# A change to a kernel

A Trainium2 kernel in raw Bass. Each change is traced through the code before it is run; then its result is given, and at the end why.

## The inputs

From the reference program:

~~~python
D_MODEL = 1024
BATCH = 1
SEQ = 256
DEPTH = 2
N_MIXERS = 2
D_PLE = 256
D_FF = 2816
RMS_EPS = 1e-6
SSD_EXPAND = 2
SSD_D_INNER = SSD_EXPAND * D_MODEL
SSD_HEAD_DIM = 64
SSD_HEADS = SSD_D_INNER // SSD_HEAD_DIM
SSD_GROUPS = 8
SSD_D_STATE = 128
SSD_CONV = 5
SSD_CHUNK = 128
SSD_BC = SSD_GROUPS * SSD_D_STATE
SSD_CONV_DIM = SSD_D_INNER + 4 * SSD_BC
SSD_IN_DIM = SSD_D_INNER + SSD_CONV_DIM + 2 * SSD_HEADS
GRID_W = 64
NA_HEAD_DIM = 64
NA_HEADS = D_MODEL // NA_HEAD_DIM
NA_WIN_ROWS = 8
NA_WIN_COLS = 16
NA_QBLOCK_COLS = 16
NA_KBLOCK_COLS = NA_QBLOCK_COLS + NA_WIN_COLS
NA_RPB_ROWS = 2 * NA_WIN_ROWS - 1
NA_RPB_COLS = 2 * NA_WIN_COLS - 1
N_SSD_LAYERS = (DEPTH + 1) // 2
N_NA_LAYERS = DEPTH // 2
DEPTH_2 = 1
HEAD_DIM = 64
N_HEADS_SB = 8
N_HEADS_FOX = 8
N_HEADS_MOBA = 8
BRANCH_WIDTH = 8 * HEAD_DIM
N_BRANCH = 3
D_FF_2 = 4 * D_MODEL
Q_BLOCK = 128
MOBA_BLOCK = 256
MOBA_TOPK = 3
MOBA_Q_CHUNK = 32
NEG_INF = -1e30
FORGET_BIAS_INIT = 2.0
def setup_inputs(seed=0):
    out = dict(first_inputs(seed))
    for name, value in second_inputs(seed + 1).items():
        if name != "x":
            out[name + "_2"] = value
    return out
def setup_inputs(seed=0):
    import zlib
    import numpy as np
    out = dict(_drawn_inputs(seed))
    spreads = {}
    factors = {'ffn1_norm': 4.668,
     'ffn2_norm': 7.13,
     'ple_norm': 27.648,
     'ple_post_norm': 21.557,
     'ssd_d': 7.285,
     'ssd_norm': 4.05,
     'na_q_norm': 24.889,
     'na_k_norm': 28.426,
     'na_rpb': 64.0,
     'norm_mix_2': 7.272,
     'norm_mlp_2': 17.704,
     'norm_final_2': 7.432,
     'b_forget_2': 2.8}
    for name, (base, spread) in spreads.items():
        noise = np.random.default_rng([zlib.crc32(name.encode()), seed]).standard_normal(out[name].shape)
        drawn = base * np.exp(spread * noise) if base else spread * noise
        out[name] = __import__('jax').numpy.asarray(drawn.astype(out[name].dtype))
    for name, factor in factors.items():
        out[name] = (out[name] * factor).astype(out[name].dtype)
    return out
~~~

## The kernel

This version passes the check below. Parts that the changes do not touch are left out, as marked.

~~~python
from contextlib import ExitStack
import numpy as np
import concourse.bass as bass
from concourse import mybir
F32 = mybir.dt.float32
F32R = mybir.dt.float32r
ALU = mybir.AluOpType
ACT = mybir.ActivationFunctionType
AX = mybir.AxisListType.X
P = 128
D = 1024
EPS = 1e-6
BIG = 1e30
NRAW, NSPL = 4, 3
# ... lines 15 to 21 left out
C_HALF = C_NEG + 1
NCST = C_HALF + 2
NORMS = ["ffn1_norm", "mix_norm", "ffn2_norm", "ple_norm"]
PR_N = 0
PR_MIX2, PR_MLP2 = 64, 72
# ... lines 27 to 53 left out
class Queue:
    def __init__(self, name):
        self.name, self.items, self.count = name, [], 0
    def __call__(self, fn, *waits, inc=True):
        self.items.append((fn, [w for w in waits if w is not None], inc))
# ... lines 59 to 61 left out
    def emit(self, eng, sems):
        met = {}
        for fn, waits, inc in self.items:
# ... lines 65 to 69 left out
            if inc:
                done.then_inc(sems[self.name], 1)
def program(nc, dr, mem, banks, order):
    T, V, A, G = Queue("T"), Queue("V"), Queue("A"), Queue("G")
    S, AD = Queue("S"), A
    sems_used = {}
    found = []
    def mm(out, lhsT, rhs, *w, start, stop, inc=False, skip=False):
        return T(lambda: nc.tensor.matmul(out, lhsT, rhs, start=start, stop=stop, skip_group_check=skip), *w, inc=inc)
    def tr(out, in_, *w, inc=False):
        return T(lambda: nc.tensor.transpose(out, in_, ident), *w, inc=inc)
    def act(out, in_, func, *w, **kw):
        return A(lambda: nc.scalar.activation(out, in_, func, **kw), *w)
    def tt(q, out, a, b, op, *w):
        e = nc.vector if q is V else nc.gpsimd
        return q(lambda: e.tensor_tensor(out, a, b, op), *w)
    def ts(q, out, a, s1, s2, op0, op1, *w):
        e = nc.vector if q is V else nc.gpsimd
        if op1 is None:
            return q(lambda: e.tensor_scalar(out, a, s1, None, op0), *w)
        return q(lambda: e.tensor_scalar(out, a, s1, s2, op0, op1), *w)
    def stt(out, a, s, b, op0, op1, *w):
        return V(lambda: nc.vector.scalar_tensor_tensor(out, a, s, b, op0, op1), *w)
    def f(x):
        return x.bitcast(F32)
    def dma(q, name, out, in_, *w):
        e = nc.sync if q is S else nc.scalar if q is A else nc.gpsimd
        sems_used[name] = sems_used.get(name, 0) + 16
        q(lambda: e.dma_start(out, in_).then_inc(dr["sems"][name], 16), *w, inc=False)
        return (name, sems_used[name])
    cst, prm, hwb = mem["cst"], mem["prm"], mem["hwb"]
    h, st = mem["h"], mem["st"]
    hThi, hTlo = mem["hThi"], mem["hTlo"]
# ... lines 103 to 106 left out
    half = cst[:, C_HALF:C_HALF + 2]
    U, LO = cst[:, C_U:C_U + P], cst[:, C_LO:C_LO + P]
    SU, SL, NLO = cst[:, C_SU:C_SU + P], cst[:, C_SL:C_SL + P], cst[:, C_NLO:C_NLO + P]
    bf = [[] for _ in range(8)]
    class Rot:
        def __init__(self, *ids):
            self.ids, self.i = ids, 0
        def get(self):
            b = self.ids[self.i % len(self.ids)]
            self.i += 1
# ... lines 117 to 128 stand in the diff
            self.landed, self.hi_t, self.lo_t, self.rel = {}, {}, {}, {}
            self.pool_lo = False
        def load(self, n):
            if order is None or n >= len(order):
                return
            pieces, a, b = order[n]
            slot = mem["raw"][:, n % NRAW, 0:a * b].rearrange("p (a b) -> p a b", a=a)
            w = [self.hi_t[n - NRAW], self.lo_t[n - NRAW]] if n >= NRAW else []
            c = 0
            for src in pieces:
# ... lines 139 to 150 left out
        def take(self, pieces, a, b):
            n = self.taken
            self.taken += 1
            if order is None:
                found.append((pieces, a, b))
                n = 0
                v = lambda m: mem[m][:, 0, 0:a * b].rearrange("p (a b) -> p a b", a=a)
                return n, v("whi"), v("wlo"), []
            while self.split_n < len(order) and self.split_n <= n + NSPL - 1:
                self.split(self.split_n)
                self.split_n += 1
            v = lambda m: mem[m][:, n % NSPL, 0:a * b].rearrange("p (a b) -> p a b", a=a)
            return n, v("whi"), v("wlo"), [self.hi_t[n], self.lo_t[n]]
        def done(self, n, tok):
            self.rel[n] = tok
    W = Stream()
    def wsrc(w, k0, nk, c0, nc_):
        return w[k0 * P:(k0 + nk) * P, c0:c0 + nc_].rearrange("(k p) c -> p k c", p=P)
    def featmajor(out, hi, lo, j, rhi, rlo, nk, *w, xw=None):
        for k in range(nk):
            wk = list(w) if k == 0 else []
            if xw is not None:
                wk += xw[k]
            mm(out, hi[:, k, j:j + P], rhi[:, k, :], *wk, start=k == 0, stop=False)
# ... lines 175 to 209 stand in the diff
        bank = banks[b]
        src = [bank[:, j * 256:j * 256 + 256] for j in range(2)]
        g = [prm[:, gcol + j:gcol + j + 1] for j in range(2)]
        for j in range(2):
            e1 = act(hi[:, k0 + j, :], src[j], ACT.Identity, *w, scale=g[j])
        toks = []
        for j in range(2):
            e2 = stt(lo[:, k0 + j, :], src[j], g[j], f(hi[:, k0 + j, :]), ALU.mult, ALU.subtract, e1)
            toks.append([e1, e2])
# ... lines 219 to 236 stand in the diff
    acc = [[banks[4 + 2 * t + c] for c in range(2)] for t in range(2)]
    accb = [[4 + 2 * t + c for c in range(2)] for t in range(2)]
    hT_free = [None]
# ... lines 240 to 256 stand in the diff
        for c in range(chunks + 1):
            if c < chunks:
                slot = nchunk[0] % 3
                nchunk[0] += 1
                pe = {}
                bs = [rot.get(), rot.get()]
                for half_ in range(2):
                    col = half_ * nf + c * 256 if gated else (c * 2 + half_) * 256
                    n, hi, lo, w = W.take([wsrc(w_up, 0, 8, col, 256)], 8, 256)
# ... lines 266 to 284 left out
                else:
                    for j in range(2):
                        b = bs[j]
                        e0 = act(fa[:, j, :], banks[b][:, :], ACT.Relu, pe[j, 1], fa_free.get(j))
# ... lines 289 to 292 left out
                        e2 = act(hi4, fa[:, j, :], ACT.Identity, e1, aT_free.get(("m", c % 2)))
                        e3 = tt(V, lo4, fa[:, j, :], f(hi4), ALU.subtract, e2, aT_free.get(("m", c % 2)))
                        fa_free[j] = e3
                        act_tok[c] += [[e2, e3]] * 2
            if c >= 1:
                p = c - 1
                wid = 1 if gated else 2
                for q in range(wid):
                    n, hi, lo, w = W.take([wsrc(w_down, (p * wid + q) * 2, 2, 0, D)], 2, D)
                    if gated:
                        sl = (nchunk[0] - (2 if c < chunks else 1)) % 3
                        xh, xl = aThi[:, sl, :, :], aTlo[:, sl, :, :]
# ... lines 305 to 337 stand in the diff
        outs = [[banks[4 + 2 * t + c] for c in range(2)] for t in range(2)]
        out = [[], []]
        for c in range(2):
# ... lines 341 to 353 stand in the diff
                out[t].append(e2)
        return out
    def ssd(h_tok):
        m = mem
        xs, gate, yThi, yTlo = m["xs"], m["gate"], m["yThi"], m["yTlo"]
        w_in, w_out = dr["ssd_w_in"][0], dr["ssd_w_out"][0]
        dtb, alog, dsk = rows[:, 0:64], rows[:, 64:128], rows[:, 128:160]
        dt, dta, cumk, dtmp = (m["dts"][:, i, :, :] for i in range(4))
        dkd, eoff, dtd, aexp = (m["dts2"][:, i, :] for i in range(4))
        xw = norm_T(h_tok, PR_N + 8 * 1, hT_free[0])
        rot = Rot(0, 1, 2, 3)
        gtok = {}
        for c in range(4):
            b2 = [rot.get(), rot.get()]
            for k in range(2):
                n, hi, lo, w = W.take([wsrc(w_in, 4 * k, 4, c * 512, 512)], 4, 512)
                fw = bf[b2[0]] + bf[b2[1]] if k == 0 else []
                last = tokmajor([[banks[b][:, :]] for b in b2], hi, lo, hThi, hTlo, 4 * k, 4, k == 0, k == 1, *w, *fw,
                                xw=xw[4 * k:4 * k + 4] if c == 0 else None)
                W.done(n, last)
            for t in range(2):
                e = act(gate[:, 2 * c:2 * c + 2, t, :], banks[b2[t]][:, :].rearrange("p (g c) -> p g c", g=2), ACT.Silu, last)
                bf[b2[t]] = [e]
                gtok[2 * c] = gtok[2 * c + 1] = e
        A(lambda: nc.scalar.preload_act_table_set("natural_log_exp_and_others"), inc=False)
        n, hi, lo, w = W.take([wsrc(w_in, 0, 8, 8192, 64)], 8, 64)
        b2 = [rot.get(), rot.get()]
# ... lines 381 to 391 stand in the diff
        b = rot.get()
        o = banks[b]
        mm(o[:, 0:32], U, dta[:, 0, 0:32], e, *bf[b], start=True, stop=True)
        mm(o[:, 32:64], LO, dta[:, 0, 32:64], start=True, stop=True)
        mm(o[:, 64:96], U, dta[:, 1, 0:32], start=True, stop=True)
        mm(o[:, 96:128], LO, dta[:, 1, 32:64], start=True, stop=True)
        mm(o[:, 128:160], SL, dta[:, 0, 0:32], start=True, stop=True)
        pe = mm(o[:, 160:192], SU, dta[:, 1, 32:64], start=True, stop=True, inc=True)
        ecum = V(lambda: nc.vector.tensor_copy(cumk, o[:, 0:128].rearrange("p (t c) -> p t c", t=2)), pe)
        e1 = act(dkd, o[:, 128:192], ACT.Exp, ecum)
        e2 = act(eoff[:, 0:32], o[:, 32:64], ACT.Exp, pe)
        eeo = act(eoff[:, 32:64], o[:, 64:96], ACT.Exp, pe)
        bf[b] = [eeo]
# ... lines 405 to 446 left out
        def x_silu():
            if convd:
                g, sl, ev = convd.pop()
                late.append((g, [act(cv[:, sl[j], :], cv[:, sl[j], :], ACT.Silu, ev[j]) for j in range(2)]))
        for g in range(8):
            n, hi, lo, w = W.take([wsrc(w_in, 0, 8, 2048 + g * 256, 256)], 8, 256)
            b = prot.get()
            for j in range(2):
                pe = featmajor(banks[b][:, j * 256:j * 256 + 256], hi, lo, j * P, hThi, hTlo, 8, *w, *(bf[b] if j == 0 else []))
            W.done(n, pe)
            x_silu()
            if len(late) == 2:
                x_rows(*late.pop(0))
# ... lines 460 to 466 stand in the diff
        etok, cbtok, wtok, ygtok = {}, {}, {}, {}
        units = [(t, d) for t in range(2) for d in range(2)]
        def project(g, d):
            base = 4096 + 2048 * d
            n, hi, lo, w = W.take([wsrc(w_in, 0, 8, base + g * P, P), wsrc(w_in, 0, 8, base + 1024 + g * P, P)], 8, 256)
            b = prot.get()
            for j in range(2):
                pe = featmajor(banks[b][:, j * 256:j * 256 + 256], hi, lo, j * P, hThi, hTlo, 8, *w, *(bf[b] if j == 0 else []))
            W.done(n, pe)
            hT_free[0] = pe
            def after():
                ev = conv(b, [16 + 16 * d + g, 24 + 16 * d + g], [2 * d, 2 * d + 1], pe, True)
                for j in range(2):
                    i = 2 * d + j
                    e1 = act(th[:, i, :], cv[:, i, :], ACT.Tanh, ev[j], th_free.get(i))
                    e2 = stt(bc[:, g % 2, i, :], th[:, i, :], 1.0, cv[:, i, :], ALU.add, ALU.mult, e1, free.get(("bc", g % 2)))
                    cv_free[i] = th_free[i] = e2
                    bctok[g, d] = e2
            return after
        def scaled_x(g):
            hs = lambda x: x.rearrange("p t (h c) -> p t h c", h=4)
            for d in range(2):
                dv = dt[:, :, 32 * d + 4 * g:32 * d + 4 * g + 4].unsqueeze(3).to_broadcast([P, 2, 4, 64])
                tt(G, hs(xd[:, g % 2, d, :, :]), hs(xs[:, g, :, :]), dv, ALU.mult, xtok[g], edt, free.get(("xd", g % 2)))
                dv2 = dtd[:, 32 * d + 4 * g:32 * d + 4 * g + 4].unsqueeze(2).to_broadcast([P, 4, 64])
                e = tt(G, xdd[:, g % 2, d, :].rearrange("p (h c) -> p h c", h=4),
# ... lines 493 to 499 stand in the diff
                for j in range(4):
                    hh = 32 * d + 4 * g + j
                    mm(banks[b][:, j * P:(j + 1) * P], dhi[:, t, hh:hh + 1].to_broadcast([P, P]), (Ur, LOr)[d],
                       edl, eur, *(bf[b] if j == 0 else []), start=True, stop=False)
                    pe = mm(banks[b][:, j * P:(j + 1) * P], dlo[:, t, hh:hh + 1].to_broadcast([P, P]), (Ur, LOr)[d],
                            start=False, stop=True, inc=j == 3)
# ... lines 506 to 535 left out
        def outputs(g):
            mm(banks[7][:, 256:512], cbo[:, 0:P], xdd[:, g % 2, 0, :], cbtok[g], xdtok[g], *bf[7], start=True, stop=True)
            pe7 = mm(banks[7][:, 0:256], cbo[:, P:2 * P], xdd[:, g % 2, 1, :], start=True, stop=True, inc=True)
            free["cbo"] = pe7
            first = True
            for t, d in units:
                for j in range(4):
                    w = (bf[6] if first else []) + ([wtok[t, d]] if j == 0 else [])
                    pey = mm(banks[6][:, t * 256 + j * 64:t * 256 + j * 64 + 64], Wt[:, t, d, j * P:(j + 1) * P],
                             xd[:, g % 2, d, t, j * 64:(j + 1) * 64], *w, start=first, stop=t == 1 and d == 1 and j == 3,
                             inc=j == 3 and t + d == 2, skip=True)
                    first = False
            free["W"] = free["xd", g % 2] = pey
            y2 = yt[:, g % 2, :, :].rearrange("p t c -> p (t c)")
# ... lines 550 to 572 stand in the diff
        x_silu()
        x_rows(*late.pop(0))
        x_rows(*late.pop(0))
        aft()
        scaled_x(0)
        project(0, 1)()
        decays(0)
        for g in range(8):
# ... lines 581 to 606 stand in the diff
        w_qkv, w_out = dr["na_w_qkv"][0], dr["na_w_out"][0]
        xw = norm_T(h_tok, PR_N + 8 * 5, hT_free[0])
        eq = ts(V, st[:, 32:33], prm[:, PR_QN:PR_QN + 1], 0.125, None, ALU.mult, None, pin)
        gains = [st[:, 32:33], prm[:, PR_KN:PR_KN + 1]]
        rot, trot = Rot(0, 1, 2, 3), Rot(4, 5, 6, 7)
        qfree, sqfree = {}, {}
# ... lines 613 to 615 left out
        def transposes(item):
            which, c, toks = item
# ... lines 618 to 667 left out
        rot = Rot(0, 1, 2, 3, 4, 5, 6, 7)
        oThi, oTlo = hThi, hTlo
        free = {}
        bmt = {}
        nam = cst[:, C_NA:C_NA + 64].unsqueeze(1).to_broadcast([P, 4, 64])
        def bias(hd):
            for t in range(2):
                base = tb[:, hd, :]
                ap = list(base.ap)
# ... lines 677 to 682 stand in the diff
            blk, p0 = hd // 2, 64 * (hd % 2)
            b = rot.get()
            for t in range(2):
                pe = mm(banks[b][:, t * 256:t * 256 + 256], qT[p0:p0 + 64, blk, t * P:(t + 1) * P], kT[p0:p0 + 64, blk, :],
                        ttok[0, blk], ttok[1, blk], *(bf[b] if t == 0 else []), start=True, stop=True, inc=t == 1)
            i = hd % 3
            e = tt(V, sr[:, i, :], banks[b][:, :], bm[:, i, :, :].rearrange("p t c -> p (t c)"), ALU.add, pe, bmt[hd], free.get(("sr", i)))
# ... lines 690 to 711 left out
        def stage3(hd):
# ... lines 713 to 720 left out
            if hd % 2:
                k = hd // 2
                e1 = act(oThi[:, k, :], banks[b][:, 0:256], ACT.Identity, pe, hT_free[0])
                e2 = tt(V, oTlo[:, k, :], banks[b][:, 0:256], f(oThi[:, k, :]), ALU.subtract, e1)
                bf[b] = [e1, e2]
                otok[k] = [e1, e2]
        otok = {}
        bias(0)
        bias(1)
        for i in range(18):
            if i < 16:
                if i + 2 < 16:
                    bias(i + 2)
                stage1(i)
            if 1 <= i < 17:
                stage2(i - 1)
            if i >= 2:
                stage3(i - 2)
        out = [[], []]
        for c in range(2):
            bs = [4 + 2 * t + c for t in range(2)]
# ... lines 742 to 756 stand in the diff
        lsg, cq, lt = m["lsg"], m["cq"], m["lt"]
        oT = m["oT"]
        w_in = dr["w_in_2"][0]
        xw = norm_T(h_tok, PR_MIX2, hT_free[0])
        rot = Rot(0, 1, 2, 3)
        qktok, vtok = {}, {}
        firstx = [xw]
        def qk_tile(col, which, half_):
            n, hi, lo, w = W.take([wsrc(w_in, 0, 8, col + half_ * 256, 256)], 8, 256)
# ... lines 766 to 770 left out
            e = act(qk[:, which, 2 * half_:2 * half_ + 2, :].rearrange("p a b -> p (a b)"), banks[b][:, :], ACT.Identity, pe,
                    scale=0.125 if which % 2 == 0 else 1.0)
            bf[b] = [e]
            qktok[which, 2 * half_] = qktok[which, 2 * half_ + 1] = e
        def v_tiles(col, br):
            b2 = [rot.get(), rot.get()]
            for k in range(2):
                n, hi, lo, w = W.take([wsrc(w_in, 4 * k, 4, col, 512)], 4, 512)
                fw = bf[b2[0]] + bf[b2[1]] if k == 0 else []
# ... lines 780 to 786 left out
        for br in range(3):
            for x in range(2):
                for half_ in range(2):
                    qk_tile(cols[br] + 512 * x, 2 * br + x, half_)
            v_tiles(cols[br] + 1024, br)
        n, hi, lo, w = W.take([wsrc(w_in, 0, 8, 3072, 8)], 8, 8)
        b2 = [rot.get(), rot.get()]
# ... lines 794 to 800 stand in the diff
        e = act(lt[:, :, :], lt[:, :, :], ACT.Exp, e, scale=-1.0)
        e = act(lt[:, :, :], lt[:, :, :], ACT.Ln, e, bias=one)
        elsg = stt(lsg[:, :, :], lsg[:, :, :], 0.0, lt[:, :, :], ALU.min, ALU.subtract, e)
        b = rot.get()
        mm(banks[b][:, 0:8], U, lsg[:, 0, :], elsg, *bf[b], start=True, stop=True)
        mm(banks[b][:, 8:16], U, lsg[:, 1, :], start=True, stop=False)
        pe = mm(banks[b][:, 8:16], one.to_broadcast([P, P]), lsg[:, 0, :], start=False, stop=True, inc=True)
        ecq = V(lambda: nc.vector.tensor_copy(cq[:, :, :], banks[b][:, 0:16].rearrange("p (t c) -> p t c", t=2)), pe)
        bf[b] = [ecq]
# ... lines 810 to 822 left out
        free, state = {}, {}
# ... lines 824 to 906 left out
        otok = {}
# ... lines 908 to 930 left out
        mixhi, mixlo, mix = m["mixhi"], m["mixlo"], m["mix"]
# ... lines 932 to 936 left out
        mtok, rel = {}, {}
        for br in range(3):
# ... lines 939 to 945 left out
            for c in range(2):
                n, hi, lo, w = W.take([wsrc(dr["w_branch_2"][0, br], 0, 4, c * 512, 512)], 4, 512)
                for q in range(4):
# ... lines 949 to 953 left out
                    if q % 2:
# ... lines 955 to 967 left out
                        if br == 2:
                            a1 = act(fl(mixhi[:, bk, :]), fl(mix[:, bk, :]), ACT.Identity, e)
                            a2 = tt(V, fl(mixlo[:, bk, :]), fl(mix[:, bk, :]), f(fl(mixhi[:, bk, :])), ALU.subtract, a1)
                            mtok[blk - 1, "s"] = mtok[blk, "s"] = [a1, a2]
                W.done(n, pe)
            rel[br] = pe
        hT_free[0] = pe
        out = [[], []]
        for c in range(2):
            bs = [4 + 2 * t + c for t in range(2)]
# ... lines 978 to 1014 stand in the diff
        fin = dma(S, "d_out", outd[:, t, :], xn[:, t, :], e)
    S(lambda: nc.sync.nop(), fin, inc=False)
    return dict(T=T, V=V, A=A, G=G, S=S), found
def layout(nc):
    at = [16512]
    mem = {}
    def put(name, shape, dt=F32, offset=None):
        size = int(np.prod(shape[1:])) * 4
        o = at[0] if offset is None else offset
        mem[name] = nc.alloc_sbuf_tensor_at(name, list(shape), dt, offset=o)
        if offset is None:
            at[0] += (size + 63) // 64 * 64
        return o + (size + 63) // 64 * 64
# ... lines 1028 to 1039 left out
    put("oT", [P, 12, 256], F32, a0)
    put("raw", [P, NRAW, TILE])
    put("whi", [P, NSPL, TILE], F32R)
    put("wlo", [P, NSPL, TILE], F32R)
    z = at[0]
    def phase(*items):
        o = z
        for name, shape, *dt in items:
            o = put(name, shape, dt[0] if dt else F32, o)
# ... lines 1049 to 1056 stand in the diff
    end = phase(("xs", [P, 8, 2, 256]), ("gate", [P, 8, 2, 256]), ("bc", [P, 2, 4, 256]), ("xd", [P, 2, 2, 2, 256]), ("xdd", [P, 2, 2, 256]),
          ("E", [P, 4, 512]), ("Wt", [P, 2, 2, 512]), ("cv", [P, 4, 256]), ("th", [P, 4, 256]))
    o = a0
    for name, shape in (("cbm", [P, 4, P]), ("cbo", [P, 256]), ("yt", [P, 2, 2, 256]), ("yt2", [P, 2, 256]), ("dts", [P, 4, 2, 64]), ("dts2", [P, 4, 64])):
        o = put(name, shape, F32, o)
    put("dhi", [P, 2, 64], F32R, end)
    put("dlo", [P, 2, 64], F32R, end + 512)
    put("tri", [P, 2, P], F32R, end + 1024)
    put("yThi", [P, 16, 256], F32R, z)
    put("yTlo", [P, 16, 256], F32R, z + 16384)
    phase(("qn", [P, 4, 512]), ("nv", [P, 2, D]), ("qT", [P, 8, 256]), ("kT", [P, 8, 256]), ("tb", [P, 16, 256]), ("bm", [P, 3, 2, 256]),
          ("sr", [P, 3, 512]), ("pt", [P, 2, 512]), ("sq", [P, 2, 512]))
    phase(("qk", [P, 6, 4, 256]), ("v3", [P, 3, 2, 512]), ("gts", [P, 24, 256]), ("s1", [P, 3, 384]), ("s2", [P, 2, 384]), ("ckm", [P, 2, 384]),
          ("lsg", [P, 2, 8]), ("cq", [P, 2, 8]), ("lt", [P, 2, 8]))
    phase(("mixhi", [P, 8, 256], F32R), ("mixlo", [P, 8, 256], F32R), ("mix", [P, 8, 256]))
    return mem
def build(nc, dr):
# ... lines 1074 to 1080 stand in the diff
        q, _ = program(nc, dr, mem, banks, order)
        block = ctx.enter_context(nc.Block())
        @block.sync
        def _(e):
            q["S"].emit(e, sems)
        @block.scalar
        def _(e):
            q["A"].emit(e, sems)
        @block.vector
        def _(e):
            q["V"].emit(e, sems)
        @block.gpsimd
        def _(e):
            q["G"].emit(e, sems)
        @block.tensor
        def _(e):
            q["T"].emit(e, sems)
# ... lines 1098 to 1107 left out
    prm = [columns(a[n][i]) for i in range(2) for n in NORMS]
# ... lines 1109 to 1117 left out
    dr, ins = {}, {}
    for name, v in arrays.items():
        ins["in_" + name] = v
        dr[name] = nc.dram_tensor("in_" + name, v.shape, F32, kind="ExternalInput").ap()
# ... lines 1122 to 1125 left out
~~~

## The check

Each version is built for the chip and then run in the instruction-level simulator with its race detector on. The run must end, and the outputs must be finite and agree with the reference within bounds. A version can fail by a data race, a semaphore race, a deadlock, NaN or inf, wrong values, a read of memory that it has not written, or a refusal by the build. The simulator fills memory that was never written with NaN and refuses most reads of bytes that still belong to an earlier tile.

## Change 1, to the kernel above

~~~diff
--- before.py
+++ after.py
@@ -117,12 +117,12 @@
             return b
     xin = dma(S, "d_x", h[:, :, :], dr["x"].rearrange("a (t p) d -> p (a t) d", p=P))
     cin = dma(A, "d_c", cst[:, :], dr["cst"])
-    dma(A, "d_p", prm[:, :], dr["prm"])
+    pin = dma(A, "d_p", prm[:, :], dr["prm"])
     rows = mem["rows"]
-    dma(A, "d_p", rows[:, 0:64], dr["ssd_dt_bias"].rearrange("a b c -> a (b c)").partition_broadcast(P))
-    dma(A, "d_p", rows[:, 64:128], dr["ssd_a_log"].rearrange("a b c -> a (b c)").partition_broadcast(P))
-    dma(A, "d_p", rows[:, 128:160], dr["ssd_d"].partition_broadcast(P))
-    pin = dma(A, "d_p", rows[:, 160:168], dr["b_forget_2"].partition_broadcast(P))
+    dma(A, "d_r", rows[:, 0:64], dr["ssd_dt_bias"].rearrange("a b c -> a (b c)").partition_broadcast(P))
+    dma(A, "d_r", rows[:, 64:128], dr["ssd_a_log"].rearrange("a b c -> a (b c)").partition_broadcast(P))
+    dma(A, "d_r", rows[:, 128:160], dr["ssd_d"].partition_broadcast(P))
+    rin = dma(A, "d_r", rows[:, 160:168], dr["b_forget_2"].partition_broadcast(P))
     class Stream:
         def __init__(self):
             self.taken = self.split_n = self.dma_n = 0
@@ -175,35 +175,39 @@
             mm(out, hi[:, k, j:j + P], rlo[:, k, :], start=False, stop=False)
             last = mm(out, lo[:, k, j:j + P], rhi[:, k, :], start=False, stop=k == nk - 1, inc=k == nk - 1)
         return last
-    def tokmajor(outs, hi, lo, xhi, xlo, k0, nk, first, final, *w, xw=None):
+    def tokmajor(outs, hi, lo, xhi, xlo, k0, nk, first, final, *w, xw=None, ends=None):
         last = None
-        for k in range(nk):
-            for t in range(2):
-                xh, xl = xhi[:, k0 + k, t * P:(t + 1) * P], xlo[:, k0 + k, t * P:(t + 1) * P]
-                nco = len(outs[t])
-                wid = [o.shape[1] for o in outs[t]]
-                off = [sum(wid[:i]) for i in range(nco)]
-                wk = list(w) if k == 0 and t == 0 else []
-                if xw is not None:
-                    wk += xw[k]
-                s0 = first and k == 0
-                s1 = final and k == nk - 1
-                for c in range(nco):
-                    mm(outs[t][c], xh, hi[:, k, off[c]:off[c] + wid[c]], *(wk if c == 0 else []), start=s0, stop=False)
-                for c in range(nco):
-                    mm(outs[t][c], xh, lo[:, k, off[c]:off[c] + wid[c]], start=False, stop=False)
-                for c in range(nco):
-                    e = k == nk - 1 and t == 1 and c == nco - 1
-                    last = mm(outs[t][c], xl, hi[:, k, off[c]:off[c] + wid[c]], start=False, stop=s1, inc=e)
+        order_kt = [(k, t) for k in range(nk) for t in range(2)] if ends is None else [(k, t) for t in range(2) for k in range(nk)]
+        for i, (k, t) in enumerate(order_kt):
+            xh, xl = xhi[:, k0 + k, t * P:(t + 1) * P], xlo[:, k0 + k, t * P:(t + 1) * P]
+            nco = len(outs[t])
+            wid = [o.shape[1] for o in outs[t]]
+            off = [sum(wid[:i]) for i in range(nco)]
+            wk = list(w) if i == 0 else []
+            if xw is not None:
+                wk += xw[k]
+            s0 = first and k == 0
+            s1 = final and k == nk - 1
+            for c in range(nco):
+                mm(outs[t][c], xh, hi[:, k, off[c]:off[c] + wid[c]], *(wk if c == 0 else []), start=s0, stop=False)
+            for c in range(nco):
+                mm(outs[t][c], xh, lo[:, k, off[c]:off[c] + wid[c]], start=False, stop=False)
+            for c in range(nco):
+                e = k == nk - 1 and (ends is not None or t == 1 and c == nco - 1)
+                last = mm(outs[t][c], xl, hi[:, k, off[c]:off[c] + wid[c]], start=False, stop=s1, inc=e)
+                if ends is not None and k == nk - 1:
+                    ends[t].append(last)
         return last
-    ss, ms, rs = st[:, 0:2], st[:, 2:4], st[:, 4:6]
+    ss, ms, rs = st[:, 0:4], st[:, 4:6], st[:, 6:8]
     xn = mem["xn"]
     xnfree = [None]
-    def rstd(h_tok, n_cols):
+    def rstd(h_tok):
         out = []
         for t in range(2):
-            a = act(xn[:, t, :], h[:, t, :], ACT.Square, *h_tok[t], xnfree[0], accum_out=ss[:, t:t + 1])
-            b = ts(V, ms[:, t:t + 1], ss[:, t:t + 1], 1.0 / n_cols, EPS, ALU.mult, ALU.add, a)
+            for c in range(2):
+                k = slice(c * 512, (c + 1) * 512)
+                a = act(xn[:, t, k], h[:, t, k], ACT.Square, h_tok[t][c], xnfree[0], scale=1.0 / 32, accum_out=ss[:, 2 * t + c:2 * t + c + 1])
+            b = ts(V, ms[:, t:t + 1], ss[:, 2 * t:2 * t + 1], ss[:, 2 * t + 1:2 * t + 2], EPS, ALU.add, ALU.add, a)
             out.append(tt(G, rs[:, t:t + 1], ms[:, t:t + 1], half[:, t:t + 1], ALU.pow, b, cin))
         return out
     def parts(b, hi, lo, k0, gcol, *w):
@@ -219,18 +223,21 @@
         bf[b] = [e2]
         return toks
     def norm_T(h_tok, gcol, hT_free):
-        r = rstd(h_tok, D)
-        x = [ts(V, xn[:, t, :], h[:, t, :], rs[:, t:t + 1], None, ALU.mult, None, r[t]) for t in range(2)]
+        r = rstd(h_tok)
+        bs = [0, 1, 2, 3]
+        last = {}
+        for t in range(2):
+            x = [ts(V, xn[:, t, c * 512:(c + 1) * 512], h[:, t, c * 512:(c + 1) * 512], rs[:, t:t + 1], None, ALU.mult, None, r[t])
+                 for c in range(2)]
+            for b in bs:
+                for j in range(2):
+                    k = 2 * b + j
+                    last[b] = tr(banks[b][:, j * 256 + t * P:j * 256 + t * P + P], xn[:, t, k * P:(k + 1) * P],
+                                 x[k // 4], cin, *(bf[b] if t + j == 0 else []), inc=t + j == 2)
         toks = []
-        rot = Rot(0, 1, 2, 3)
-        for k0 in range(0, 8, 2):
-            b = rot.get()
-            w = bf[b] + [x[1], cin]
-            for j in range(2):
-                for t in range(2):
-                    c = j * 256 + t * P
-                    last = tr(banks[b][:, c:c + P], xn[:, t, (k0 + j) * P:(k0 + j + 1) * P], *(w if t + j == 0 else []), inc=t + j == 2)
-            toks += parts(b, hThi, hTlo, k0, gcol + k0, last, pin, hT_free)
+        for b in bs:
+            toks += parts(b, hThi, hTlo, 2 * b, gcol + 2 * b, last[b], pin, hT_free)
+        last = last[3]
         xnfree[0] = last
         return toks
     ftmp, fa = mem["ftmp"], mem["fa"]
@@ -240,17 +247,19 @@
     aT_free = {}
     fa_free, ft_free = {}, {}
     nchunk = [0]
-    def residual(last, scalar, h_tok):
+    def residual(ends, scalar, h_tok, base=4, *w):
         out = [[], []]
         for t in range(2):
             for c in range(2):
-                e = stt(h[:, t, c * 512:(c + 1) * 512], acc[t][c][:, :], scalar[t] if isinstance(scalar, list) else scalar,
-                        h[:, t, c * 512:(c + 1) * 512], ALU.mult, ALU.add, last, *h_tok[t])
-                bf[accb[t][c]] = [e]
+                o, k = banks[base + 2 * t + c], slice(c * 512, (c + 1) * 512)
+                e = stt(h[:, t, k], o, scalar[t] if isinstance(scalar, list) else scalar, h[:, t, k], ALU.mult, ALU.add,
+                        ends[t][c], h_tok[t][c], *w)
+                bf[base + 2 * t + c] = [e]
                 out[t].append(e)
         return out
-    def ffn(h_tok, gcol, w_up, w_down, chunks, gated):
+    def ffn(h_tok, gcol, w_up, w_down, chunks, gated, after=None):
         xw = norm_T(h_tok, gcol, hT_free[0])
+        aft = after() if after else None
         rot = Rot(0, 1, 2, 3)
         act_tok = {}
         nf = w_down.shape[0]
@@ -305,33 +314,35 @@
                     else:
                         xh, xl = mem["a4hi"][:, p % 2, 2 * q:2 * q + 2, :], mem["a4lo"][:, p % 2, 2 * q:2 * q + 2, :]
                     fw = sum((bf[b] for bb in accb for b in bb), []) if p == 0 and q == 0 else []
-                    last = tokmajor(acc, hi, lo, xh, xl, 0, 2, p == 0 and q == 0, p == chunks - 1 and q == wid - 1,
-                                    *w, *fw, xw=act_tok[p][2 * q:2 * q + 2])
+                    fin_ = p == chunks - 1 and q == wid - 1
+                    ends = [[], []] if fin_ else None
+                    last = tokmajor(acc, hi, lo, xh, xl, 0, 2, p == 0 and q == 0, fin_, *w, *fw, xw=act_tok[p][2 * q:2 * q + 2], ends=ends)
                     W.done(n, last)
-                aT_free[sl if gated else ("m", p % 2)] = last
-        return residual(last, 0.5 if gated else 1.0, h_tok)
-    def ple_first(i, free):
-        pT, pThi, pTlo, pp, row = mem["pT"], mem["pThi"], mem["pTlo"], mem["pp"], mem["row"]
-        ld = dma(A, "d_pt", pT[:, :, :], dr["pT"][i], *free)
-        lr = dma(A, "d_row", row[:, :], dr["ple_post_norm"][i:i + 1, :].partition_broadcast(P), *free)
+                aT_free[sl if gated else ("m", p % 2)] = aT_free["last"] = last
+        return residual(ends, 0.5 if gated else 1.0, h_tok), aft
+    def ple_first(i, free, row_free, base):
+        pT, pThi, pTlo, pp, row = (mem[x] for x in (f"pT{i}", f"pThi{i}", f"pTlo{i}", "pp", "row"))
+        ld = dma(S, "d_pt", pT[:, :, :], dr["pT"][i], *free)
+        lr = dma(S, "d_row", row[:, :], dr["ple_post_norm"][i:i + 1, :].partition_broadcast(P), row_free)
         e1 = act(pThi[:, :, :], pT[:, :, :], ACT.Identity, ld, *free)
         e2 = tt(V, pTlo[:, :, :], pT[:, :, :], f(pThi[:, :, :]), ALU.subtract, e1, *free)
         n, hi, lo, w = W.take([wsrc(dr["ple_w_proj"][i], 0, 2, 0, D)], 2, D)
-        outs = [[banks[2 * t + c] for c in range(2)] for t in range(2)]
-        fw = bf[0] + bf[1] + bf[2] + bf[3]
-        last = tokmajor([[o[:, :] for o in r] for r in outs], hi, lo, pThi, pTlo, 0, 2, True, True, *w, *fw, e1, e2)
+        outs = [[banks[base + 2 * t + c] for c in range(2)] for t in range(2)]
+        fw = sum((bf[base + x] for x in range(4)), [])
+        last = tokmajor(outs, hi, lo, pThi, pTlo, 0, 2, True, True, *w, *fw, e1, e2)
         W.done(n, last)
-        sp, mp, rp = st[:, 8:12], st[:, 12:14], st[:, 14:16]
-        for t in range(2):
-            for c in range(2):
-                o = pp[:, t, c * 512:(c + 1) * 512]
-                a = act(o, outs[t][c][:, :], ACT.Square, last, *free, accum_out=sp[:, 2 * t + c:2 * t + c + 1])
-                b = tt(V, o, outs[t][c][:, :], row[:, c * 512:(c + 1) * 512], ALU.mult, a, lr)
-                bf[2 * t + c] = [b]
-            m = tt(V, mp[:, t:t + 1], sp[:, 2 * t:2 * t + 1], sp[:, 2 * t + 1:2 * t + 2], ALU.add, a)
-            m = ts(V, mp[:, t:t + 1], mp[:, t:t + 1], 1.0 / D, EPS, ALU.mult, ALU.add, m)
-            r = tt(G, rp[:, t:t + 1], mp[:, t:t + 1], half[:, t:t + 1], ALU.pow, m)
-        return b, r
+        def after():
+            sp, mp, rp = st[:, 8:12], st[:, 12:14], st[:, 14:16]
+            for t in range(2):
+                for c in range(2):
+                    o = pp[:, t, c * 512:(c + 1) * 512]
+                    a = act(o, outs[t][c], ACT.Square, last, scale=1.0 / 32, accum_out=sp[:, 2 * t + c:2 * t + c + 1])
+                    b = tt(V, o, outs[t][c], row[:, c * 512:(c + 1) * 512], ALU.mult, a, lr)
+                    bf[base + 2 * t + c] = [b]
+                m = ts(V, mp[:, t:t + 1], sp[:, 2 * t:2 * t + 1], sp[:, 2 * t + 1:2 * t + 2], EPS, ALU.add, ALU.add, a)
+                r = tt(G, rp[:, t:t + 1], mp[:, t:t + 1], half[:, t:t + 1], ALU.pow, m)
+            return b, r
+        return after
     def ple_second(i, h_tok, first):
         pp, sg, rp = mem["pp"], mem["sg"], st[:, 14:16]
         xw = norm_T(h_tok, PR_N + 8 * (4 * i + 3), hT_free[0])
@@ -341,13 +352,14 @@
             for k in range(2):
                 n, hi, lo, w = W.take([wsrc(dr["ple_w_gate"][i], 4 * k, 4, c * 512, 512)], 4, 512)
                 fw = bf[4 + c] + bf[6 + c] if k == 0 else []
-                last = tokmajor([[outs[t][c][:, :]] for t in range(2)], hi, lo, hThi, hTlo, 4 * k, 4, k == 0, k == 1, *w, *fw,
-                                xw=xw[4 * k:4 * k + 4] if c == 0 else None)
+                ends = [[], []] if k else None
+                last = tokmajor([[outs[t][c]] for t in range(2)], hi, lo, hThi, hTlo, 4 * k, 4, k == 0, k == 1, *w, *fw,
+                                xw=xw[4 * k:4 * k + 4] if c == 0 else None, ends=ends)
                 W.done(n, last)
                 hT_free[0] = last
             for t in range(2):
                 o = sg[:, t, c * 512:(c + 1) * 512]
-                e0 = act(o, outs[t][c][:, :], ACT.Sigmoid, last)
+                e0 = act(o, outs[t][c], ACT.Sigmoid, ends[t][0])
                 bf[4 + 2 * t + c] = [e0]
                 e1 = stt(o, o, rp[:, t:t + 1], pp[:, t, c * 512:(c + 1) * 512], ALU.mult, ALU.mult, e0, *first)
                 e2 = tt(V, h[:, t, c * 512:(c + 1) * 512], h[:, t, c * 512:(c + 1) * 512], o, ALU.add, e1)
@@ -381,11 +393,11 @@
         last = tokmajor([[banks[b][:, 0:64]] for b in b2], hi, lo, hThi, hTlo, 0, 8, True, True, *w, *bf[b2[0]], *bf[b2[1]])
         W.done(n, last)
         for t in range(2):
-            e = tt(V, dta[:, t, :], banks[b2[t]][:, 0:64], dtb, ALU.add, last, pin)
+            e = tt(V, dta[:, t, :], banks[b2[t]][:, 0:64], dtb, ALU.add, last, rin)
             bf[b2[t]] = [e]
         e = act(dtmp, dta, ACT.Abs, e)
         e = act(dtmp, dtmp, ACT.Exp, e, scale=-1.0)
-        ea = act(aexp, alog, ACT.Exp, pin)
+        ea = act(aexp, alog, ACT.Exp, rin)
         e = act(dtmp, dtmp, ACT.Ln, e, cin, bias=one)
         edt = stt(dt, dta, 0.0, dtmp, ALU.max, ALU.add, e)
         e = edta = stt(dta, dt, -1.0, aexp.unsqueeze(1).to_broadcast([P, 2, 64]), ALU.mult, ALU.mult, edt, ea)
@@ -460,7 +472,7 @@
             sl = [(2 * g) % 4, (2 * g + 1) % 4]
             convd.append((g, sl, conv(b, [2 * g, 2 * g + 1], sl, pe, False)))
         bc, xd, xdd, E, Wt, cbm, cbo = m["bc"], m["xd"], m["xdd"], m["E"], m["Wt"], m["cbm"], m["cbo"]
-        yt, yt2 = m["yt"], m["yt2"]
+        yt, yt2, sqj = m["yt"], m["yt2"], m["row"][:, :].rearrange("p (g t c) -> p g t c", g=2, t=2)
         ssy = st[:, 16:32]
         rot3 = Rot(2, 3, 5)
         free, ytok, bctok, xdtok, sktok = {}, {}, {}, {}, {}
@@ -493,7 +505,7 @@
                        xs[:, g, d, :].rearrange("p (h c) -> p h c", h=4), dv2, ALU.mult, edtd, free.get(("xd", g % 2)))
                 xdtok[g] = e
             dv = dsk[:, 4 * g:4 * g + 4].unsqueeze(1).unsqueeze(3).to_broadcast([P, 2, 4, 64])
-            sktok[g] = tt(G, hs(yt[:, g % 2, :, :]), hs(xs[:, g, :, :]), dv, ALU.mult, pin, free.get(("yt", g % 2)), ygtok[g - 2][1] if g >= 2 else None)
+            sktok[g] = tt(G, hs(yt[:, g % 2, :, :]), hs(xs[:, g, :, :]), dv, ALU.mult, rin, free.get(("yt", g % 2)), ygtok[g - 2][1] if g >= 2 else None)
         def decays(g):
             for u, (t, d) in enumerate(units):
                 b = rot3.get()
@@ -550,23 +562,23 @@
             z2 = yt2[:, :, :].rearrange("p t c -> p (t c)")
             ev = eoff.rearrange("p (t h) -> p t h", t=2)[:, :, 4 * g:4 * g + 4].unsqueeze(3).to_broadcast([P, 2, 4, 64])
             e2 = tt(V, yt2[:, :, :].rearrange("p t (h c) -> p t h c", h=4), banks[7][:, :].rearrange("p (t h c) -> p t h c", t=2, h=4), ev,
-                    ALU.mult, pe7, eeo, free.get("yt2"))
+                    ALU.mult, pe7, eeo, ygtok[g - 1][0] if g else None)
             bf[7] = [e2]
             e1 = tt(V, y2, banks[6][:, :], y2, ALU.add, pey, sktok[g])
             bf[6] = [e1]
             e1 = tt(G, y2, y2, z2, ALU.add, e1, e2)
             e1 = tt(G, y2, y2, gate[:, g, :, :].rearrange("p t c -> p (t c)"), ALU.mult, e1, gtok[g])
-            for t in range(2):
-                e2 = act(yt2[:, t, :], yt[:, g % 2, t, :], ACT.Square, e1, accum_out=ssy[:, 2 * g + t:2 * g + t + 1])
-            free["yt2"] = e2
-            ygtok[g] = [e1, e2]
+            ygtok[g] = [e1]
         def columns_of(g):
-            b = rot3.get()
+            b = rot3.get() if g < 7 else 5
             for j in range(2):
                 for t in range(2):
                     pe = tr(banks[b][:, j * 256 + t * P:j * 256 + t * P + P], yt[:, g % 2, t, j * P:(j + 1) * P],
                             ygtok[g][0], *(bf[b] if j + t == 0 else []), inc=j + t == 2)
             free["yt", g % 2] = pe
+            for t in range(2):
+                e2 = act(sqj[:, g % 2, t, :], yt[:, g % 2, t, :], ACT.Square, ygtok[g][0], ygtok[g - 2][1] if g > 1 else None, accum_out=ssy[:, 2 * g + t:2 * g + t + 1])
+            ygtok[g].append(e2)
             ytok[g] = parts(b, yThi, yTlo, 2 * g, PR_SSD + 2 * g, pe, xdtok[g], sktok[g])
         W.pool_lo = True
         aft = project(0, 0)
@@ -581,26 +593,32 @@
             if g < 7:
                 project(g + 1, 0)()
             products(g)
+            if g < 7:
+                aft = project(g + 1, 1)
             if g:
                 columns_of(g - 1)
             if g < 7:
                 scaled_x(g + 1)
                 decays(g + 1)
-                project(g + 1, 1)()
+                aft()
             outputs(g)
-        columns_of(7)
+        W.pool_lo = False
+        acc0 = [[banks[2 * t + c] for c in range(2)] for t in range(2)]
+        free_at = free["W"]
+        for g in range(8):
+            if g == 7:
+                columns_of(7)
+            n, hi, lo, w = W.take([wsrc(w_out, 2 * g, 2, 0, D)], 2, D)
+            fw = bf[0] + bf[1] + bf[2] + bf[3] if g == 0 else []
+            ends = [[], []] if g == 7 else None
+            last = tokmajor(acc0, hi, lo, yThi, yTlo, 2 * g, 2, g == 0, g == 7, *w, *fw, xw=ytok[g], ends=ends)
+            W.done(n, last)
         e2 = ygtok[7][1]
-        W.pool_lo = False
-        e = V(lambda: nc.vector.tensor_reduce(ss, ssy.rearrange("p (g t) -> p t g", t=2), AX, ALU.add), e2)
-        e = ts(V, ms, ss, 1.0 / 2048, EPS, ALU.mult, ALU.add, e)
+        e = V(lambda: nc.vector.tensor_reduce(ss[:, 0:2], ssy.rearrange("p (g t) -> p t g", t=2), AX, ALU.add), e2)
+        e = ts(V, ms, ss[:, 0:2], 1.0 / 2048, EPS, ALU.mult, ALU.add, e)
         r = tt(G, rs, ms, half, ALU.pow, e)
-        for g in range(8):
-            n, hi, lo, w = W.take([wsrc(w_out, 2 * g, 2, 0, D)], 2, D)
-            fw = bf[4] + bf[5] + bf[6] + bf[7] if g == 0 else []
-            last = tokmajor(acc, hi, lo, yThi, yTlo, 2 * g, 2, g == 0, g == 7, *w, *fw, xw=ytok[g])
-            W.done(n, last)
-        ht = [t + [r] for t in h_tok]
-        return residual(last, [rs[:, 0:1], rs[:, 1:2]], ht), last
+        first = ple_first(0, [free_at], e2, 4)
+        return residual(ends, [rs[:, 0:1], rs[:, 1:2]], h_tok, 0, r), first
     def natt(h_tok, tb_tok):
         m = mem
         qn, v, qT, kT, tb, bm, sr, pt, sq = m["qn"], m["nv"], m["qT"], m["kT"], m["tb"], m["bm"], m["sr"], m["pt"], m["sq"]
@@ -677,6 +695,7 @@
                 win = bass.AP(base.tensor, base.offset + 249 - (3 - 2 * t) * 31, [list(ap[0]), [-31, 4], [-1, 64]])
                 bmt[hd] = tt(G, bm[:, hd % 3, t, :].rearrange("p (r c) -> p r c", r=4), win, nam, ALU.add, *tb_tok, cin,
                              free.get(("bm", hd % 3)))
+        free["q"] = qfree[0]
         state = {}
         mx, nm, rsum, rinv = st[:, 136:142], st[:, 142:148], st[:, 148:154], st[:, 154:160]
         def stage1(hd):
@@ -742,15 +761,18 @@
             for k in range(2):
                 n, hi, lo, w = W.take([wsrc(w_out, 4 * k, 4, c * 512, 512)], 4, 512)
                 fw = bf[bs[0]] + bf[bs[1]] if k == 0 else []
-                last = tokmajor([[banks[b][:, :]] for b in bs], hi, lo, oThi, oTlo, 4 * k, 4, k == 0, k == 1, *w, *fw,
-                                xw=[otok[4 * k + x] for x in range(4)])
+                ends = [[], []] if k else None
+                last = tokmajor([[banks[b]] for b in bs], hi, lo, oThi, oTlo, 4 * k, 4, k == 0, k == 1, *w, *fw,
+                                xw=[otok[4 * k + x] for x in range(4)], ends=ends)
                 W.done(n, last)
                 hT_free[0] = last
-            for t in range(2):
-                e = tt(V, h[:, t, c * 512:(c + 1) * 512], banks[bs[t]][:, :], h[:, t, c * 512:(c + 1) * 512], ALU.add, last, *h_tok[t])
+            if c:
+                first = ple_first(1, [free["q"], free["pt", 0], free["pt", 1]], None, 0)
+            for t in range(2):
+                e = tt(V, h[:, t, c * 512:(c + 1) * 512], banks[bs[t]], h[:, t, c * 512:(c + 1) * 512], ALU.add, ends[t][0], h_tok[t][c])
                 bf[bs[t]] = [e]
                 out[t].append(e)
-        return out, last
+        return out, first
     def three(h_tok):
         m = mem
         qk, v3, gts, s1, s2, ck = m["qk"], m["v3"], m["gts"], m["s1"], m["s2"], m["ckm"]
@@ -794,7 +816,7 @@
         last = tokmajor([[banks[b][:, 0:8]] for b in b2], hi, lo, hThi, hTlo, 0, 8, True, True, *w, *bf[b2[0]], *bf[b2[1]])
         W.done(n, last)
         for t in range(2):
-            e = tt(V, lsg[:, t, :], banks[b2[t]][:, 0:8], rows[:, 160:168], ALU.add, last, pin)
+            e = tt(V, lsg[:, t, :], banks[b2[t]][:, 0:8], rows[:, 160:168], ALU.add, last, rin)
             bf[b2[t]] = [e]
         A(lambda: nc.scalar.preload_act_table_set("natural_log_exp_and_others"), inc=False)
         e = act(lt[:, :, :], lsg[:, :, :], ACT.Abs, e)
@@ -978,37 +1000,37 @@
             for k in range(2):
                 n, hi, lo, w = W.take([wsrc(dr["w_out_2"][0], 4 * k, 4, c * 512, 512)], 4, 512)
                 fw = bf[bs[0]] + bf[bs[1]] if k == 0 else []
-                last = tokmajor([[banks[b][:, :]] for b in bs], hi, lo, mixhi, mixlo, 4 * k, 4, k == 0, k == 1, *w, *fw,
-                                xw=[mtok[4 * k + x, "s"] for x in range(4)])
+                ends = [[], []] if k else None
+                last = tokmajor([[banks[b]] for b in bs], hi, lo, mixhi, mixlo, 4 * k, 4, k == 0, k == 1, *w, *fw,
+                                xw=[mtok[4 * k + x, "s"] for x in range(4)], ends=ends)
                 W.done(n, last)
             for t in range(2):
-                e = tt(V, h[:, t, c * 512:(c + 1) * 512], banks[bs[t]][:, :], h[:, t, c * 512:(c + 1) * 512], ALU.add, last, *h_tok[t])
+                e = tt(V, h[:, t, c * 512:(c + 1) * 512], banks[bs[t]], h[:, t, c * 512:(c + 1) * 512], ALU.add, ends[t][0], h_tok[t][c])
                 bf[bs[t]] = [e]
                 out[t].append(e)
         return out, last
     for n in range(NRAW):
         W.load(n)
-    h_tok = [[xin], [xin]]
+    h_tok = [[xin, xin], [xin, xin]]
     tb_tok = []
+    rp = dr["rpb"]
     for i in range(2):
         base = PR_N + 32 * i
-        h_tok = ffn(h_tok, base, dr["ffn1_w_gu"][i], dr["ffn1_w_down"][i], 11, True)
+        h_tok, _ = ffn(h_tok, base, dr["ffn1_w_gu"][i], dr["ffn1_w_down"][i], 11, True)
         if i == 0:
-            h_tok, last = ssd(h_tok)
+            h_tok, first = ssd(h_tok)
         else:
-            h_tok, last = natt(h_tok, tb_tok)
-        first = ple_first(i, [last])
-        h_tok = ffn(h_tok, base + 16, dr["ffn2_w_gu"][i], dr["ffn2_w_down"][i], 11, True)
+            h_tok, first = natt(h_tok, tb_tok)
+        h_tok, first = ffn(h_tok, base + 16, dr["ffn2_w_gu"][i], dr["ffn2_w_down"][i], 11, True, first)
         if i == 0:
-            rp = dr["rpb"]
             for half_ in range(2):
                 src = bass.AP(rp.tensor, 464 - 249 - 15 - (4 - half_) * 31, [[1, 64], [465, 16], [1, 250]])
-                tb_tok = [dma(S, "d_tb", mem["tb"][64 * half_:64 * half_ + 64, :, 0:250], src, last)]
+                tb_tok = [dma(S, "d_tb", mem["tb"][64 * half_:64 * half_ + 64, :, 0:250], src, aT_free["last"])]
         h_tok = ple_second(i, h_tok, first)
     h_tok, last = three(h_tok)
     lr = dma(A, "d_row", mem["row"][:, :], dr["norm_final_2"].rearrange("(a d) -> a d", a=1).partition_broadcast(P), last)
-    h_tok = ffn(h_tok, PR_MLP2, dr["w_up_2"][0], dr["w_down_2"][0], 8, False)
-    r = rstd(h_tok, D)
+    h_tok, _ = ffn(h_tok, PR_MLP2, dr["w_up_2"][0], dr["w_down_2"][0], 8, False)
+    r = rstd(h_tok)
     outd = dr["out"].rearrange("a (t p) d -> p (a t) d", p=P)
     for t in range(2):
         e = stt(xn[:, t, :], h[:, t, :], rs[:, t:t + 1], mem["row"][:, :], ALU.mult, ALU.mult, r[t], lr)
@@ -1049,8 +1071,11 @@
         if o > 229368:
             raise ValueError(f"{items[-1][0]} ends at {o}")
         return o
-    phase(("ftmp", [P, 2, 256]), ("fa", [P, 2, 512]), ("pp", [P, 2, D]), ("pT", [P, 2, 256]), ("pThi", [P, 2, 256], F32R),
-          ("pTlo", [P, 2, 256], F32R), ("xn", [P, 2, D]))
+    phase(("ftmp", [P, 2, 256]), ("fa", [P, 2, 512]), ("pp", [P, 2, D]), ("xn", [P, 2, D]))
+    for i, o in enumerate((z + 33 * 1024, z + 0)):
+        put(f"pT{i}", [P, 2, 256], F32, o)
+        put(f"pThi{i}", [P, 2, 256], F32R, o + 2048)
+        put(f"pTlo{i}", [P, 2, 256], F32R, o + 4096)
     put("sg", [P, 2, D], F32, z + 48 * 1024 + 64)
     put("a4hi", [P, 2, 4, 256], F32R, z + 40960)
     put("a4lo", [P, 2, 4, 256], F32R, z + 40960 + 8192)
@@ -1074,7 +1099,7 @@
     mem = layout(nc)
     with ExitStack() as ctx:
         banks = [ctx.enter_context(nc.psum_tensor(f"bank{i}", [P, 512], F32))[:, :] for i in range(8)]
-        names = ["T", "V", "A", "G", "S", "d_x", "d_c", "d_p", "d_pt", "d_row", "d_tb", "d_out"] + [f"d_w{i}" for i in range(NRAW)]
+        names = ["T", "V", "A", "G", "S", "d_x", "d_c", "d_p", "d_r", "d_pt", "d_row", "d_tb", "d_out"] + [f"d_w{i}" for i in range(NRAW)]
         sems = {n: ctx.enter_context(nc.semaphore("s_" + n)) for n in names}
         dr = dict(dr, sems=sems)
         _, order = program(nc, dr, mem, banks, None)
~~~

### Trace

1. Hunks, in order.
- Constant loads: `prm` stays on `d_p` (`pin`, 16); the four `rows` loads go to `d_r` (`rin`, 64).
- `tokmajor` gains `ends`: t outermost, one token per (t, c).
- `ss` is st 0:4, `ms` 4:6, `rs` 6:8. `rstd` squares half rows at scale 1/32.
- `norm_T` transposes t-outer into fixed banks 0 to 3.
- `residual` takes `ends` and `base`; `ffn` takes `after`, called behind `norm_T`.
- `ple_first` takes `base`, loads on S, and returns a closure that reads its banks.
- `ple_second` uses `ends`.
- ssd: squares move to `sqj` in `row`, in `columns_of`; `project(g+1,1)` is split; `w_out` uses banks 0 to 3; `ple_first` has base 4.
- natt: `free["q"]`; `ple_first(1, ..., 0)` before the c=1 adds.
- three: `rin`, `ends`. Main: the `tb` load waits on `aT_free["last"]`. Layout: `pT0` at z+33792, `pT1` at z. Semaphore `d_r` is named.

2. Loads. `d_p` now counts 16 and `d_r` 4*16 = 64; `rin` is the last token, 64, so all four have landed. Printed readers of `rows` (dtb, alog, dsk, 160:168) all moved to `rin`. Closed by `names`, which holds `"d_r"`.

3. `rstd`. Squares of x/32 sum to x²/1024, so the mean is right. `ts(V, ms..., ss[:, 2*t], ss[:, 2*t+1], EPS, ALU.add, ALU.add, a)` waits on the c=1 square; ScalarE is in order and its semaphore counts completions, so c=0 is covered. `sp` starts at st 8, above `rs` at 6:8. The numbers agree.

4. Does `xn` get overwritten under the last `w_out` matmuls? yThi spans z to z+16384; xn spans z+14336 to z+22528, so xn[:,0,0:512] is yThi blocks 14 and 15. At g=7 the t=0 end comes before the t=1 matmuls that read those blocks. The residual waits only on `ends[0][0]`, `r` and the older `h_tok[0][0]`. However, `ple_first(0)` is emitted between: its `W.take` for tile n splits up to n+2, whose slot (n+2)%3 is that of tile n-1, the g=7 weights. Reusing that slot needs `rel[n-1]`, the final t=1 matmul, ahead of the Square on A. The body of `split` is left out. No printed line shows a definite race, and the slot rule orders it.

5. ssd tokens. `ygtok[g]` gets its second entry in `columns_of(g)`. Trip g=1: `columns_of(0)` runs, then `scaled_x(2)` reads `ygtok[0][1]`: present. Trip g=6: `columns_of(5)`, then `scaled_x(7)` reads `ygtok[5][1]`: present. `yt2` is rewritten in `outputs(g)` after `ygtok[g-1][0]`, the gate multiply that itself waits for the add reading z2. `columns_of(7)` uses bank 5, outside acc0. `row` is reloaded behind `e2 = ygtok[7][1]`, the last square. These orders hold.

6. `pT0`, z+33792 to z+39936, lies in `bc` (z+32768 to z+40960). Its DMA waits on `free_at`, the last T token of `outputs(7)`; matmuls complete in program order, so the T readers of `bc` are done. `tb` covers z+32768 to z+49152 and waits on the last down matmul of ffn2, behind the pThi0 and pTlo0 readers. Ordered.

7. Layer 0 banks. acc0 and the residual use banks 0 to 3; `ple_first` fills 4 to 7. `ffn` then runs `norm_T` on banks 0 to 3 with `bf` set by the residual. `after()` reads 4 to 7 and sets `bf[4..7]`, before the down projection computes `fw`. The projection survives until it is read.

8. Layer 1 banks. `first = ple_first(1, [free["q"], ...], None, 0)` gives base 0: `outs = [[banks[base + 2 * t + c] ...` are banks 0 to 3. Nothing in `ple_first` evacuates them or updates `bf[0..3]`. natt's adds read banks 4 to 7. Then `ffn(h_tok, base + 16, ..., first)` begins:
`xw = norm_T(h_tok, gcol, hT_free[0])`
`aft = after() if after else None`
`norm_T` has `bs = [0, 1, 2, 3]` and issues `tr(banks[b][:, j * 256 + t * P: ...])`. Per bank, j=0,1 and t=0,1 cover columns 0 to 511 whole.

9. Does a wait hold these transposes back until the projection is read? Their waits are `x[k // 4]`, `cin` and `bf[b]`. `bf[0..3]` still holds the tokens from natt's heads, met already since the projection's own `fw` used them. TensorE runs the transposes after the projection matmuls, so every one of the four banks is overwritten. The reads, `act(o, outs[t][c], ACT.Square, last, ...)` and `tt(V, o, outs[t][c], row...)`, sit on A and V behind the `parts` instructions, which wait on `last[b]` for every bank. So they always see the transposed normalised h, never `ple_w_proj` output. Setting `bf[base + ...]` happens only afterwards.

10. Is that a race or a value fault? Writer and late reader are ordered: transposes, then `parts` waiting on `last[b]`, then the Squares on the same in-order queue. V likewise waits on `last[b]` through e1. The up projection's next use of banks 0 to 3 waits for `b`. Nothing is unordered. The bytes are written and finite, so no NaN either: `pp` = transposed xn times the row, and `rp` the rstd of that.

11. Size of the effect. `ple_second(1, ...)` adds sigmoid * rp * pp into h over all 256 tokens and 1024 columns. The post norm gain is scaled by 21.557, so a unit-RMS vector of wrong content times a large gain enters h, which then feeds the second model and the output.

12. Remaining places. S waits in `ple_first` name only tokens emitted earlier, so no cycle arises. `pT1` (z to z+6144) lies in `qn` and waits for `free["q"]` and both `pt` tokens; the lines setting `qfree[0]` and the `pt` tokens are left out. `d_row` counts 16, 32, 48, each awaited before the next. The three `ends` uses read banks already closed by their own last matmul.

13. Weighing. Steps 4 and 12 leave only possible hazards with an ordering path. Step 8 is certain on every schedule: layer 1's projection in banks 0 to 3 is destroyed by `norm_T` before `after()` reads it, with all accesses ordered and finite. The forecast is that the run ends cleanly and the comparison with the reference fails.

Verdict before the run: it gives wrong values (chance of passing: 4 in 100).

### Result

The version failed with a data race.

~~~text
PsumBankConflict: PSUM bank conflict (core 0): DVE READ(bank0) and the earlier Activation READ(bank0) both use PSUM bank 0, partitions 0-31, and nothing orders them: the earlier instruction is Activation instruction #667 and engine DVE is only synchronized with Activation instructions through #660.
Prior Instruction I-2270 : ACT Activation out=[dt.float32@pp_66_set:[[2048, 128], [1, 512]], dt.float32@st_54_set+8:[[256, 128], [1, 1]]] in=[dt.float32@bank0_set:[[512, 128], [1, 512]], 0, 0.03125, 0] func=ActivationFunctionType.Square  update:S[s_A]++1
Current Instruction I-4980 : DVE TensorScalarPtr wait:S[s_A]>=654 out=[dt.float32r@hTlo_57_set:[[2048, 128], [1, 256]]] in=[dt.float32@bank0_set:[[512, 128], [1, 256]], dt.float32@prm_50_set+48:[[386, 128], [1, 1]], dt.float32@hThi_56_set:[[2048, 128], [1, 256]]] op0=AluOpType.mult reverse0=False op1=AluOpType.subtract reverse1=False apply_transpose=False is_tensor_scalar_addr=False is_scalar_tensor_tensor=True is_tensor_tensor_scan=False negate_second_output=False  update:S[s_V]++1
~~~

## Trying a fix

Step 8 found this. Bank0 is layer 1's projection: the Activation Square (#667) writes `st`+8, `sp` column 0; the DVE read with `prm`+48 is `parts` of that layer's ffn2 `norm_T`. DVE knows Activation only through #660, so the two reads are unordered, against step 10.

~~~diff
--- before.py
+++ after.py
@@ -758,5 +758,5 @@
         out = [[], []]
         for c in range(2):
-            bs = [4 + 2 * t + c for t in range(2)]
+            bs = [2 * t + c for t in range(2)]
             for k in range(2):
                 n, hi, lo, w = W.take([wsrc(w_out, 4 * k, 4, c * 512, 512)], 4, 512)
@@ -768,5 +768,5 @@
                 hT_free[0] = last
             if c:
-                first = ple_first(1, [free["q"], free["pt", 0], free["pt", 1]], None, 0)
+                first = ple_first(1, [free["q"], free["pt", 0], free["pt", 1]], None, 4)
             for t in range(2):
                 e = tt(V, h[:, t, c * 512:(c + 1) * 512], banks[bs[t]], h[:, t, c * 512:(c + 1) * 512], ALU.add, ends[t][0], h_tok[t][c])
~~~

Layer 1 now mirrors layer 0: natt's output product and adds use banks 0 to 3, whose `bf` makes `norm_T` wait, and the projection stays in 4 to 7 until `after()` reads it and sets `bf[4..7]`. Changing the base alone would hit natt's adds. No space or count changes. The remaining risk is a later fault in layer 1, `three` or the final norm, or head tokens on left-out lines; it looks small. Chance of passing: 87 in 100.

The patched version passed the check.

The pass confirms that with both edits the check finds no fault and the values agree; the patched version was not run on a chip. It cures the fault: the early projection, the deferred `after()` and the per-half ends all stay, and no wait is added. The try's "Step 8 found this" holds for the overwritten projection only. No step names the reported pair of reads, and when the Square reads bank 0 the bank holds the transposes, no longer the projection. Neither edit was run alone. The printed code shows no third place to mend, since layer 0's call already has base 4.

## Why change 1 failed

The rule that decides the case is that ScalarE and VectorE may not use one PSUM bank and quadrant together, reads against reads included; it is stated in the Trainium skill's page "PSUM — Partial Sum Buffer". Before the change, `ple_first` read its banks at once and set `bf`, for which `norm_T` waited.

A chip is harmed: the projection is lost on every schedule. Overlapping reads would also raise `PSUM_COLLISION`; whether they overlap is timing.

The trace in hindsight. Steps 8 and 9 found the right line and a real value fault; the run stopped before any comparison, so the wrong values were not seen in a run. Step 10 went wrong with "Nothing is unordered". It checked the transposes against the late reads, writer against reader, and did not ask whether the two readers of one bank are ordered.

The printed code shows the gap. `act(o, outs[t][c], ACT.Square, last, ...)` carries a TensorE token only, while `parts` leaves its VectorE read in `bf[b] = [e2]`, a token the Square never takes. "V likewise waits on `last[b]` through e1" orders V behind A's first reads, not A's Square behind V. Step 13 repeated the error with "all accesses ordered". In layer 0 base 4 keeps the two readers in different banks, as step 7 found. In the patched version layer 1 has the same separation, so the value fault of step 8 is gone with the race.

To carry over. When a PSUM read is deferred past another routine, list every access to that bank in between, on every engine, and check read against read between ScalarE and VectorE where they share a quadrant of it, as well as overwrites. A wait on the original matmul orders none of those accesses.
